# A change to a kernel

A Trainium2 kernel in raw Bass. Each change is traced through the code before it is run; then its result is given, and at the end why.

## The inputs

From the reference program:

~~~python
D_MODEL = 2048
BATCH = 1
SEQ = 512
DEPTH = 1
DEC_BATCH = 8
DEC_SEQ = 1
PAST_LEN = 4096
PAGE_SIZE = 128
SSD_HEADS = 16
SSD_HEAD_DIM = 64
SSD_WIDTH = SSD_HEADS * SSD_HEAD_DIM
SSD_GROUPS = 2
SSD_STATE = 128
SSD_CONV_DIM = SSD_WIDTH + 2 * SSD_GROUPS * SSD_STATE
GDN_HEADS = 8
GDN_HEAD_DIM = 128
GDN_WIDTH = GDN_HEADS * GDN_HEAD_DIM
GDN_CONV_DIM = 3 * GDN_WIDTH
MEM_TOKENS = 256
MEM_HEADS = 4
MEM_HEAD_DIM = 128
MEM_WIDTH = MEM_HEADS * MEM_HEAD_DIM
MIX_WIDTH = SSD_WIDTH + GDN_WIDTH + MEM_WIDTH
CONV_WIDTH = 4
CHUNK = 64
EPS = 1e-6
IN_SIZES = (SSD_CONV_DIM, SSD_HEADS, GDN_CONV_DIM, GDN_HEADS, GDN_HEADS, MEM_WIDTH, MIX_WIDTH)
IN_COLS = SSD_CONV_DIM + SSD_HEADS + GDN_CONV_DIM + 2 * GDN_HEADS + MEM_WIDTH + MIX_WIDTH
kernel_name = "hymba_ssd_gdn_memory_decoder_step"
~~~

The reference program's inputs, by name, type and shape:

~~~text
x_prompt: float32 [1, 512, 2048]
x_sample: float32 [8, 1, 2048]
mem_prompt: float32 [1, 256, 2048]
state_ssd_conv: float32 [1, 8, 3, 1536]
state_ssd: float32 [1, 8, 16, 64, 128]
state_gdn_conv: float32 [1, 8, 3, 3072]
state_gdn: float32 [1, 8, 8, 128, 128]
cache_mem_k: float32 [1, 8, 256, 4, 128]
cache_mem_v: float32 [1, 8, 256, 4, 128]
norm_w: float32 [1, 2048]
w_in: float32 [1, 2048, 7712]
ssd_conv_w: float32 [1, 4, 1536]
ssd_conv_b: float32 [1, 1536]
ssd_dt_bias: float32 [1, 16]
ssd_A_log: float32 [1, 16]
ssd_D: float32 [1, 16]
gdn_conv_w: float32 [1, 4, 3072]
gdn_dt_bias: float32 [1, 8]
gdn_A_log: float32 [1, 8]
mem_norm_w: float32 [1, 2048]
w_mem_kv: float32 [1, 2048, 1024]
mix_norm_w: float32 [1, 2560]
w_out: float32 [1, 2560, 2048]
final_norm_w: float32 [2048]
~~~

## The kernel

This version passes the check below. Parts that the changes do not touch are left out, as marked.

~~~python
from contextlib import ExitStack
import numpy as np
import concourse.bass as bass
from concourse import mybir
from concourse.alu_op_type import AluOpType as ALU
F32 = mybir.dt.float32
F32R = mybir.dt.float32r
BF16 = mybir.dt.bfloat16
BYTES = {F32: 4, F32R: 4, BF16: 2}
ACT = mybir.ActivationFunctionType
AX = mybir.AxisListType.X
P = 128
D = 2048
KT = D // P
SEQ = 512
DB = 8
NT = DB + SEQ
HALF = NT // 2
NC = SEQ // P
EPS = 1e-6
SSD_H, SSD_P, SSD_G, SSD_N = 16, 64, 2, 128
SSD_W = SSD_H * SSD_P
SSD_CONV = SSD_W + 2 * SSD_G * SSD_N
GDN_H = 8
GDN_W = GDN_H * P
GDN_CONV = 3 * GDN_W
MEM_T, MEM_H = 256, 4
MEM_W = MEM_H * P
MIX = SSD_W + GDN_W + MEM_W
ET = MIX // P
CW = 4
COL_DT = SSD_CONV
COL_QKV = COL_DT + SSD_H
COL_B = COL_QKV + GDN_CONV
COL_QM = COL_B + 2 * GDN_H
COL_Z = COL_QM + MEM_W
IN_COLS = COL_Z + MIX
N_SSD_T = SSD_CONV // P
N_GDN_T = GDN_CONV // P
NCONV = N_SSD_T + N_GDN_T
SM = SSD_H + 2 * GDN_H
UNIT = 1024
NRAW = 3
LEVELS = [1, 2, 4, 8, 16, 32, 64]
SLOT = [8 + e for e in range(8)] + [e - 8 for e in range(8, 16)] + list(range(16, 20))
TILES = [("ssd", i, P * i) for i in range(N_SSD_T)]
for _j in range(3):
    TILES.append(("gdn", _j * GDN_H, COL_QKV + P * _j * GDN_H))
TILES += [("qm", i, COL_QM + P * i) for i in range(MEM_H)]
for _h in range(1, GDN_H):
    for _j in range(3):
        TILES.append(("gdn", _j * GDN_H + _h, COL_QKV + P * (_j * GDN_H + _h)))
TILES += [("z", e, COL_Z + P * e) for e in range(ET)]
NTILE = len(TILES)
CONV_SEQ = [n for n, t in enumerate(TILES) if t[0] in ("ssd", "gdn")]
QM_SEQ = [n for n, t in enumerate(TILES) if t[0] == "qm"]
Z_SEQ = [n for n, t in enumerate(TILES) if t[0] == "z"]
FIN_V = 10
N_UNITS = KT + 2 * NTILE + KT * ET // 8
GSTEPS = 30
PAUSE = ("pause",)
PAUSES = {
    "ssdend": 1, "gdn 0": 1, "gdn 3": 1, "gdn 18": 1, "gdn 29": 8, "att 1": 1, "decssd": 1, "decssdy": 2,
    "decgdn 0": 1, "decgdn 1": 1, "decattp": 3, "decatty": 1, "decnorm": 1,
}
CARRY = 22
FIRST = 19
VEC_SIZES = (KT, KT, ET, NCONV * CW, N_SSD_T, SM, SM, SSD_H, SSD_H // 2)
NVEC = sum(VEC_SIZES)
GROUPS = {
    "setup_pe": [("small_ps", 1), ("small_done", 1), ("cum_done", 1)],
    "setup_act": [("a_done", 1), ("sp_exp", 1), ("sp_ln", 1), ("beta_done", 1), ("e_da_done", 1), ("e_cum_done", 1),
                  ("e_tot_done", 1), ("w_end_exp", 1)],
    "setup_dve": [("eps_set", 2), ("ident_r", 1), ("wsm_split", 2), ("hist_step", 5), ("small_copied", 1), ("sp_abs", 1),
                  ("sp_done", 1), ("da_done", 1), ("cum_copied", 2), ("w_end_diff", 1), ("row0", 2),
                  ("w_end_done", 1), ("masks_done", 1), ("mv_done", 2)],
    "norm_act": [("rstd_ln", 1), ("rstd", 1)],
    "ssd_pe": [("s_turned", 1), ("s_stateps", 1)],
    "ssd_act": [("s_bcopy", 2), ("s_exp", 4), ("s_ysq", 1), ("s_yln", 1), ("s_yr", 1)],
    "ssd_inter_dve": [("s_inter_read", 1), ("s_inter_add", 1)],
    "ssd_end_dve": [("s_intra_read", 1), ("s_state_new", 1), ("s_red", 1), ("s_y_normed", 1)],
    "gdn_pe": [("g_turned", 1), ("g_rows", 1), ("g_gram", 1), ("g_t0_ps", 1), ("g_tf_ps", 1), ("g_res_ps", 1),
               ("g_fix_ps", 1), ("g_wt_ps", 1), ("g_y_turned", 1)],
    "gdn_act": [("g_sq", 2), ("g_ln", 1), ("g_ea", 1), ("g_ke", 1), ("g_qrow", 1), ("g_exp", 2),
                ("g_tf", 1), ("g_wt", 1), ("g_vcopy", 4), ("g_ysq", 1), ("g_yln", 1), ("g_yr", 1),
                ("g_y_copied", 1)],
    "gdn_dve": [("g_rowx", 1), ("g_row", 1), ("g_col", 1), ("g_colt", 1), ("g_scaled", 3), ("g_sub", 2),
                ("g_qg", 1), ("g_nat", 1), ("g_attn", 1), ("g_tt0", 1), ("g_resx", 1), ("g_res", 1), ("g_ttf", 1),
                ("g_state", 4), ("g_y_ss", 1), ("g_y_scaled", 1)],
    "att_pe": [("a_scores", 1), ("a_turned", 1), ("a_y_ps", 1)],
    "att_act": [("a_exp", 1), ("a_pt", 1)],
    "att_dve": [("a_max", 1), ("a_nmax", 1)],
    "att_y_act": [("a_ysq", 1), ("a_yln", 1), ("a_yr", 1), ("a_y_copied", 1)],
    "att_y_dve": [("a_rec", 1), ("a_y_div", 1), ("a_y_ss", 1), ("a_y_scaled", 1)],
    "dec_pe": [("d_k_ps", 1), ("d_bb_ps", 2), ("d_ss_ps", 1), ("d_sc_ps", 8), ("d_pt_ps", 1), ("d_pv", 8),
               ("d_yt_ps", 1), ("d_yss", 1)],
    "dec_act": [("d_k", 1), ("d_bb", 4), ("d_sq", 2), ("d_ln", 2), ("d_g", 1), ("d_pexp", 1), ("d_yt", 1),
                ("y_dec_mem", 1), ("d_ysq", 1), ("d_yln", 2), ("d_yr", 1)],
    "dec_dve": [("d_wide", 2), ("d_dtx", 1), ("d_sqv", 1), ("d_sel", 2), ("d_kq", 2), ("d_qk", 2), ("d_qsel", 1), ("d_max", 1),
                ("d_nmax", 1), ("d_rec", 1), ("d_p", 1), ("d_psel", 1), ("d_ynorm", 1), ("dec_gated", 6)],
# ... lines 101 to 105 left out
GROUP_OF = {event: group for group, events in GROUPS.items() for event, _ in events}
def spread(main, side):
    out, done = [], 0
    for i, item in enumerate(main):
        out.append(item)
        upto = (i + 1) * len(side) // len(main)
        out += [s for s in side[done:upto] if s != PAUSE]
        done = upto
    return out
def paced(side):
    out = []
    for it in side:
        step = f"{it[0]} {it[-1]}" if it[0] in ("ssd", "gdn", "att", "atty", "decgdn") else it[0]
        out += [PAUSE] * PAUSES.get(step, 0) + [it]
    return out
def proj_items(first, last):
    out = []
    for n in range(first, last):
        for k in range(KT):
            out.append(("proj", n, k))
            if k in (1, 4, 6, 8, 10, 12) and n > 0:
                out.append(("post", n - 1, (1, 4, 6, 8, 10, 12).index(k)))
    return out
def timeline():
    items = [("const",)] + [("xsq", k) for k in range(KT)] + [("xrstd",)]
    items += [("xh", k) for k in range(8)] + spread(proj_items(0, 1)[:8], [("xh", k) for k in range(8, KT)]) + [("setup",)]
    items += proj_items(0, 1)[8:] + [("small",)]
    a, b = N_SSD_T, N_SSD_T + 3 + MEM_H
    msq = [("msq", k) for k in range(KT)]
    early = [PAUSE, ("smallturn",), PAUSE, PAUSE, ("smallpost",)] + msq[:4] + [("smallpost2",)] + msq[4:10]
    early += [("smallcum",), msq[10], ("smallend",)] + msq[11:] + [("mrstd",)] + [PAUSE] * 5 + [("mh", k) for k in range(KT)]
    items += spread(proj_items(1, 4), early)
    for it in proj_items(4, a):
        items.append(it)
        if it[0] == "proj" and it[2] % 8 == 7:
            items.append(("kv", 2 * (it[1] - 4) + it[2] // 8))
    items += [("kvout",)]
    side = [("ssd", c, s) for c in range(NC) for s in range(9)] + [("ssdend",)]
    start = proj_items(a, b)
    items += start[:FIRST] + spread(start[FIRST:], paced(side))
    for h in range(GDN_H):
        main = proj_items(b + 3 * h, b + 3 * (h + 1))
        before = [("gdn", h - 1, s) for s in range(CARRY, GSTEPS)] if h else []
        items += spread(main[:FIRST], paced(before)) + spread(main[FIRST:], paced([("gdn", h, s) for s in range(CARRY)]))
    late = [("gdn", GDN_H - 1, s) for s in range(CARRY, GSTEPS)]
    for h in range(MEM_H):
        for c in range(NC):
            late += [("att", h, c, 0), ("att", h, c, 1)]
            if c == 0 and h:
                late += [("atty", h - 1, 1)]
            late += [("att", h, c, 2)]
        late += [("atty", h, 0)]
    late += [("atty", MEM_H - 1, 1), ("decssd0",)]
    for g in range(SSD_G):
        late += [("decbc", g)]
        for i in range(4 * g, 4 * g + 4):
            late += [("decssd", i), ("decssdy", i)]
    late += [("decgdn0",)] + [("decgdn", h, s) for h in range(GDN_H) for s in range(2)]
    late += [("decattk", i) for i in range(DB)] + [("decatts",), ("decattp",)] + [("decattv", i) for i in range(DB)]
    late += [("decatty", 0), ("decatty", 1), ("decnorm",), ("decgate", 0), ("decgate", 1)]
    items += spread(proj_items(b + 3 * GDN_H, NTILE - 1), paced(late))
    items += spread(proj_items(NTILE - 1, NTILE), [("yhi", e) for e in range(ET - 4)])
    items += [("ylo", 0), ("ylo", 1), ("post", NTILE - 1, 0), ("ylo", 2), ("ylo", 3), ("out", 0, 0), ("post", NTILE - 1, 1),
              ("out", 0, 1), ("post", NTILE - 1, 2), ("out", 0, 2), ("decgate", 2), ("ylo", 4), ("ylo", 5)]
    items += spread([("out", 0, e) for e in (3, 4, 5)], [("yhi", e) for e in range(ET - 4, ET)])
    for n in range(KT):
        for e in range(ET):
            if n == 0 and e < 6:
                continue
            if n == 0:
                items.append(("ylo", e))
            items.append(("out", n, e))
            if n and e in (1, 4, 7, 10):
                items.append(("fin", n - 1, (1, 4, 7, 10).index(e)))
    items += [("fin", KT - 1, s) for s in range(4)] + [("final",)]
    return items
def ring_order(items):
    order = {}
    for it in items:
        if it[0] == "kv" or it[0] == "proj" and it[2] % 8 == 0 or it[0] == "out" and (ET * it[1] + it[2]) % 8 == 0:
            order[it] = len(order)
    return order
def build(nc, I, O):
    ctx = ExitStack()
    sems = {}
    def sem(name):
        name = GROUP_OF.get(name, name)
        if name not in sems:
            sems[name] = ctx.enter_context(nc.semaphore(name))
        return sems[name]
    def upto(name, times):
        group = GROUP_OF.get(name)
        if group is None:
            return sem(name), times
        before = 0
        for other, each in GROUPS[group]:
            if other == name:
                break
            before += each
        turn, place_in_turn = divmod(times - 1, each)
        return sem(name), turn * sum(n for _, n in GROUPS[group]) + before + place_in_turn + 1
    base = [16512]
    def at(name, shape, dt, offset):
        return nc.alloc_sbuf_tensor_at(name, shape, dt, offset=offset)
    def place(name, shape, dt=F32):
        t = at(name, shape, dt, base[0])
        base[0] += (int(np.prod(shape[1:])) * BYTES[dt] + 31) // 32 * 32
        return t
    class Region:
        def __init__(self, size):
            self.start, self.next, self.end = base[0], base[0], base[0] + size
            base[0] += (size + 31) // 32 * 32
        def reset(self, to=None):
            self.next = self.start if to is None else to
        def place(self, name, shape, dt=F32):
            t = at(name, shape, dt, self.next)
            self.next += (int(np.prod(shape[1:])) * BYTES[dt] + 31) // 32 * 32
            assert self.next <= self.end, name
            return t
# ... lines 225 to 229 left out
    raw = place("w_raw", [P, NRAW, UNIT])
    w_hi = place("w_hi", [P, 2, UNIT], F32R)
    w_lo = place("w_lo", [P, 2, UNIT], F32R)
# ... lines 233 to 283 left out
    m_sq = m_w
    masks_f = at("masks_f", [P, len(LEVELS), P], F32, r_y.start)
    sp_all = at("sp_all", [P, 6, 5, SM], F32, r_y.start + 2 * NT * 4)
    sp_t = [sp_all[:, i, :, :] for i in range(6)]
# ... lines 288 to 349 left out
    ps = ctx.enter_context(nc.psum_tensor("ps", [P, 8, 512], F32))
    side = [ps[:, 4 + i, :] for i in range(4)]
    def proj_ps(n):
        b = 2 * (n % 2)
        return ps[:, b:b + 2, 0:HALF]
    def halves(ap):
        return ap.rearrange("p (j t) -> p j t", j=2)
    def flat4(t):
        return t[:, :, :].rearrange("p c t -> p (c t)")
    def quad(ap):
        return ap.rearrange("p (c t) -> p c t", c=4)
    def heads(ap):
        if len(ap.shape) == 3:
            ap = ap.rearrange("p b q -> p (b q)")
        return ap.rearrange("p (h q) -> p h q", h=SSD_H)
    def along(ap, n):
        return ap.unsqueeze(len(ap.shape)).to_broadcast(list(ap.shape) + [n])
    def across(ap, m):
        return ap.unsqueeze(1).to_broadcast([ap.shape[0], m, ap.shape[1]])
    def chunk(c):
        return slice(DB + P * c, DB + P * c + P)
    items = timeline()
    ring = ring_order(items)
    def unit_of(it):
        if it[0] == "kv":
            return ring[it], 0
        if it[0] == "proj":
            return ring["proj", it[1], it[2] // 8 * 8], it[2] % 8
        m = ET * it[1] + it[2]
        return ring[("out",) + divmod(m // 8 * 8, ET)], m % 8
    def tile_units(n):
        return ring["proj", n, 8] + 1
    kv_units = ring["kv", KT - 1] + 1
    in_units = tile_units(NTILE - 1)
    conv_at = {n: i for i, n in enumerate(CONV_SEQ)}
    z_at = {n: i for i, n in enumerate(Z_SEQ)}
    block = ctx.enter_context(nc.Block())
    def conv_index(n):
        kind, i, _ = TILES[n]
        return i if kind == "ssd" else N_SSD_T + i
    @block.sync
    def _(spe):
        sources = {}
        for it, r in ring.items():
            if it[0] == "kv":
                sources[r] = I["w_mem"][it[1]]
            elif it[0] == "proj":
                sources[r] = I["w_in"][2 * it[1] + it[2] // 8]
            else:
                sources[r] = I["w_out"][(ET * it[1] + it[2]) // 8]
        def load_unit(r):
            if r >= N_UNITS:
                return
            if r >= NRAW:
                spe.wait_ge(*upto("w_hi_done", 2 * (r - NRAW + 1)))
                spe.wait_ge(*upto("w_lo_done", 2 * (r - NRAW + 1)))
            spe.dma_start(raw[:, r % NRAW, :], sources[r]).then_inc(sem(f"w_in{r % NRAW}"), 16)
        def load_residual(j):
            spe.dma_start(fin[:, 2 * j:2 * j + 2, :], I["x_t"][:, 2 * j:2 * j + 2, :]).then_inc(sem(f"res_in{j % 2}"), 16)
        for it in items:
            k = it[0]
            if k == "const":
                spe.dma_start(csts[:, :, :], I["csts"]).then_inc(sem("csts_in"), 16)
                for j in range(8):
                    spe.dma_start(x_t[:, 2 * j:2 * j + 2, :], I["x_t"][:, 2 * j:2 * j + 2, :]).then_inc(sem(f"x_in{j}"), 16)
                spe.dma_start(vecs[:, :], I["vecs"]).then_inc(sem("vecs_in"), 16)
                load_unit(0)
                spe.dma_start(ident_f, I["ident"]).then_inc(sem("ident_in"), 16)
                load_unit(1)
                spe.dma_start(wsm_raw[:, :, :], I["w_small"]).then_inc(sem("wsm_in"), 16)
                spe.dma_start(hist3[:, :, :, :], I["hist"]).then_inc(sem("hist_in"), 16)
                load_unit(2)
                spe.dma_start(mem_t[:, :, :], I["mem_t"][:, 0:KT // 2, :]).then_inc(sem("mem_in"), 16)
                spe.dma_start(mem_t2[:, :, :], I["mem_t"][:, KT // 2:, :]).then_inc(sem("mem2_in"), 16)
            elif k == "small":
                spe.wait_ge(*upto("x_w", KT))
                spe.dma_start(masks_f[:, :, :], I["masks"]).then_inc(sem("masks_in"), 16)
            elif k == "kvout":
                spe.wait_ge(*upto("mk_done", 2))
                spe.wait_ge(*upto("mv_done", 2))
                spe.dma_start(O["p_mem_k"], mk_t[:, :, :]).then_inc(sem("out_mk"), 16)
                spe.dma_start(O["p_mem_v"], mv[:, :, :]).then_inc(sem("out_mv"), 16)
            if it in ring:
                load_unit(ring[it] + NRAW)
            if k == "out" and it[1] == 0 and it[2] == ET - 1:
                spe.wait_ge(*upto("y_hi_done", ET))
                spe.wait_ge(*upto("y_lo_g", ET // 2))
                spe.wait_ge(*upto("y_lo_v", ET // 2))
                spe.dma_start(fin_w[:, :], I["final_w"]).then_inc(sem("fin_w_in"), 16)
                load_residual(0)
                load_residual(1)
            if k == "out" and it[2] == 12 and it[1] % 2 == 1 and it[1] <= KT - 5:
                spe.wait_ge(*upto("fin_added", it[1]))
                load_residual((it[1] + 3) // 2)
            if k == "final":
                for n in range(0, KT, 2):
                    spe.wait_ge(*upto("scaled_v" if n < FIN_V else "scaled_g", (n if n < FIN_V else n - FIN_V) + 2))
                    spe.dma_start(O["y_t"][:, n:n + 2, :], fin[:, n:n + 2, :]).then_inc(sem("out_y"), 16)
        spe.wait_ge(*upto("out_mk", 16))
        spe.wait_ge(*upto("out_mv", 16))
        spe.wait_ge(*upto("out_y", 16 * KT // 2))
        spe.wait_ge(*upto("out_tails", 32))
        spe.wait_ge(*upto("out_pssd", 16))
        spe.wait_ge(*upto("out_pgdn", 16 * GDN_H))
        for j in range(4):
            spe.wait_ge(sem(f"out_st{j}"), 16 * 4)
    @block.tensor
    def _(pe):
        mm = nc.tensor.matmul
        turn = nc.tensor.transpose
        def unit_ready(g):
            pe.wait_ge(*upto("w_hi_done", 2 * (g + 1)))
            pe.wait_ge(*upto("w_lo_done", 2 * (g + 1)))
        def one(out, lhs, rhs):
            return mm(out, lhs, rhs, start=True, stop=True)
        def ssd_intra(c, qd):
            pe.wait_ge(*upto("s_scores", 4 * c + qd + 1))
            if c > 0 and qd == 0:
                pe.wait_ge(*upto("s_inter_read", c))
            if c == 0 and qd == 0:
                pe.wait_ge(*upto("s_x_read", 3))
            for j in range(4):
                h = 4 * qd + j
                last = one(heads(ps[:, 4:6, :])[:, h, :], s_l[:, qd % 2, j, :], s_xdt[:, SSD_P * h:SSD_P * h + SSD_P])
            last.then_inc(sem("s_intra"), 1)
        def ssd_turn_y(c):
            pe.wait_ge(*upto("s_y_normed", c + 1))
            pe.wait_ge(*upto("s_state_new", c + 1))
            if c + 1 < NC:
                pe.wait_ge(*upto("s_bcopy", 2 * (c + 2)))
            for i in range(8):
                last = turn(ps[:, 6:8, :].rearrange("p b (i t) -> p (b i) t", i=4)[:, i, :], s_y[:, c % 2, P * i:P * i + P], ident)
            last.then_inc(sem("s_y_turned"), 1)
        for it in items:
            k = it[0]
            if k == "xsq" and it[1] % 2 == 1:
                kk = it[1]
                if kk == 1:
                    pe.wait_ge(*upto("csts_in", 16))
                pe.wait_ge(*upto("x_sq_sum", (kk + 1) // 2))
                for hf in range(2):
                    last = mm(side[hf][:, 0:HALF], ones, x_sq[kk // 2 % 2][:, 0, HALF * hf:HALF * hf + HALF], start=kk == 1, stop=kk == KT - 1)
                last.then_inc(sem("x_sq_used"), 1)
            elif k == "msq":
                kk = it[1]
                pe.wait_ge(*upto("m_sq", kk + 1))
                mm(side[1][:, 0:MEM_T], ones, m_sq[:, kk % 2, :], start=kk == 0, stop=kk == KT - 1).then_inc(sem("m_sq_used"), 1)
            elif k == "kv":
                kk = it[1]
                g = ring[it]
                unit_ready(g)
                if kk == 0:
                    pe.wait_ge(*upto("m_hi", KT))
                    pe.wait_ge(*upto("m_lo", KT))
                hi, lo = w_hi[:, g % 2, :], w_lo[:, g % 2, :]
                for h in range(MEM_H):
                    out = side[h // 2][:, MEM_T * (h % 2):MEM_T * (h % 2) + MEM_T]
                    cols = slice(P * h, P * h + P)
                    for j, (w, a) in enumerate(((hi, mem_hi), (hi, mem_lo), (lo, mem_hi))):
                        last = mm(out, w[:, cols], a[:, kk, :], start=(kk == 0 and j == 0 and h % 2 == 0),
# ... lines 510 to 525 left out
            elif k == "smallturn":
                pe.wait_ge(*upto("small_copied", 1))
                for t in range(5):
                    cols = chunk(t) if t < NC else slice(0, P)
                    last = turn(side[3][:, SM * t:SM * t + SM], sm_t[0:SM, cols], ident[0:SM, 0:SM])
                last.then_inc(sem("small_done"), 1)
            elif k == "smallcum":
# ... lines 533 to 535 left out
                one(side[2][:, P:2 * P], ones, rhs).then_inc(sem("cum_done"), 1)
            elif k == "proj":
                n, kk = it[1], it[2]
                g, b = unit_of(it)
                if b == 0:
                    unit_ready(g)
# ... lines 542 to 546 left out
                out = proj_ps(n)
                hi = w_hi[:, g % 2, P * b:P * b + P]
                lo = w_lo[:, g % 2, P * b:P * b + P]
                for j, (w, a) in enumerate(((hi, h_hi), (hi, h_lo), (lo, h_hi))):
                    for hf in range(2):
                        last = mm(out[:, hf, :], w, a[:, kk, HALF * hf:HALF * hf + HALF],
                                  start=(kk == 0 and j == 0), stop=(kk == KT - 1 and j == 2))
                if b == 7:
                    last.then_inc(sem("unit_used"), 1)
            elif k == "ssd":
                c, s = it[1], it[2]
                if s == 0:
# ... lines 559 to 858 left out
    def _(act):
        A = nc.scalar.activation
        def split_hi(g, piece):
            if g >= N_UNITS:
                return
            if piece == 0:
                act.wait_ge(sem(f"w_in{g % NRAW}"), 16 * (g // NRAW + 1))
                if g >= 2:
                    act.wait_ge(*upto("unit_used", g - 1))
            s = slice(512 * piece, 512 * piece + 512)
            A(w_hi[:, g % 2, s], raw[:, g % NRAW, s], ACT.Copy).then_inc(sem("w_hi_done"), 1)
        def state_load(i):
            if i >= 32:
# ... lines 872 to 887 left out
        def state_step(n):
            if 2 <= n < 18:
                state_store(*divmod(n - 2, 8))
            if n >= 3:
                state_load(n + 1)
        def state_store(kind, j):
            name = ("s_ssd", "s_gdn")[kind]
            act.wait_ge(*upto("d_new", 8 * kind + j + 1))
            act.dma_start(O[name][j], d_st[:, j % 4, :, :]).then_inc(sem(f"out_st{j % 4}"), 16)
        for it in items:
# ... lines 898 to 1047 left out
            elif k == "gdn":
# ... lines 1049 to 1109 left out
                elif s == 29:
# ... lines 1111 to 1113 left out
                    A(quad(y_raw[:, h, DB:NT]), quad(side[3]), ACT.Copy).then_inc(sem("g_y_copied"), 1)
            elif k == "att":
                h, c, s = it[1:]
                i = NC * h + c
# ... lines 1118 to 1133 left out
            elif k == "atty":
# ... lines 1135 to 1144 left out
                else:
                    act.wait_ge(*upto("a_y_turned", h + 1))
                    A(quad(y_raw[:, 16 + h, DB:NT]), quad(side[3]), ACT.Copy).then_inc(sem("a_y_copied"), 1)
            elif k == "decssd0":
                act.wait_ge(*upto("g_y_copied", GDN_H))
                act.wait_ge(*upto("g_y_turned", GDN_H))
                act.wait_ge(*upto("a_y_turned", MEM_H))
                act.wait_ge(*upto("d_k_ps", 1))
                A(d_k[:, 0:2, :, :].rearrange("p v t b -> p (v t b)"), side[0][:, 0:P], ACT.Copy).then_inc(sem("d_k"), 1)
            elif k == "decbc":
                g = it[1]
                act.wait_ge(*upto("d_bb_ps", g + 1))
# ... lines 1157 to 1161 left out
                A(d_bb[:, 1, :, :].rearrange("p b n -> p (b n)"), ps[:, 6:8, :].rearrange("p b q -> p (b q)"), ACT.Copy).then_inc(sem("d_bb"), 1)
            elif k == "decssd":
                state_step(it[1])
            elif k == "decgdn0":
# ... lines 1166 to 1172 left out
                A(d_g[:, :, :, :].rearrange("p a h b -> p (a h b)"), side[0][:, P:P + 192], ACT.Copy).then_inc(sem("d_g"), 1)
            elif k == "decgdn" and it[2] == 0:
                state_step(8 + it[1])
            elif k == "decattk":
# ... lines 1177 to 1181 left out
            elif k == "decattv":
                state_step(24 + it[1])
            elif k == "decatty" and it[1] == 0:
                act.wait_ge(*upto("d_pv", DB))
                A(d_p[0:pairs, 0, :], side[3][0:pairs, 0:P], ACT.Copy).then_inc(sem("d_yt"), 1)
            elif k == "decatty":
                act.wait_ge(*upto("d_yt_ps", 1))
                A(y_dec[:, 16:20, :], side[2][:, 0:pairs].rearrange("p (b h) -> p h b", h=MEM_H), ACT.Copy).then_inc(sem("y_dec_mem"), 1)
            elif k == "decnorm":
                act.wait_ge(*upto("y_dec_mem", 1))
                act.wait_ge(*upto("y_dec_ssd", 8))
# ... lines 1193 to 1200 left out
            elif k == "yhi":
                e = it[1]
                if e == 0:
                    for j in range(4):
                        act.wait_ge(sem(f"out_st{j}"), 16 * 4)
                if e in (0, 8, 16):
                    act.wait_ge(*upto("dec_gated", 2 * (e // 8 + 1)))
                act.wait_ge(*upto("z_gated", e + 1))
                A(y_hi[:, SLOT[e], :], y_raw[:, SLOT[e], :], ACT.Copy).then_inc(sem("y_hi_done"), 1)
            elif k == "out" and unit_of(it)[1] in (0, 3):
                g, b = unit_of(it)
                split_hi(g + 1, 0 if b == 0 else 1)
            elif k == "fin" and it[2] == 1:
                n = it[1]
                act.wait_ge(*upto("fin_added", n + 1))
                if n >= 2:
                    act.wait_ge(*upto("fin_acc", n - 1))
                A(fin_sq[:, n % 2, :], fin[:, n, :], ACT.Square).then_inc(sem("fin_sq"), 1)
            elif k == "fin" and it[2] == 2:
                n = it[1]
                act.wait_ge(*upto("fin_sq", n + 1))
                if n == 0:
                    act.wait_ge(*upto("fin_w_in", 16))
                A(fin[:, n, :], fin[:, n, :], ACT.Copy, scale=fin_w[:, n:n + 1]).then_inc(sem("fin_weighted"), 1)
            elif k == "final":
                act.wait_ge(*upto("fin_ss", 1))
                A(halves(fin_r[:, :]), ps[:, 4:6, 0:HALF], ACT.Ln, scale=1.0 / D, bias=eps[:, 0:1]).then_inc(sem("fin_ln"), 1)
                act.wait_ge(*upto("fin_ln", 1))
                A(fin_r[:, :], fin_r[:, :], ACT.Exp, scale=-0.5).then_inc(sem("fin_r"), 1)
    @block.vector
    def _(dve):
        V = nc.vector
        def split_lo(g, piece):
            if g >= N_UNITS:
                return
            dve.wait_ge(*upto("w_hi_done", 2 * g + piece + 1))
            s = slice(512 * piece, 512 * piece + 512)
            V.tensor_tensor(w_lo[:, g % 2, s], raw[:, g % NRAW, s], w_hi[:, g % 2, s].bitcast(F32), ALU.subtract).then_inc(sem("w_lo_done"), 1)
        def x_lo(kk):
            dve.wait_ge(*upto("x_hi", kk + 1))
            V.tensor_tensor(h_lo[:, kk, :], x_w[:, kk % 2, :], h_hi[:, kk, :].bitcast(F32), ALU.subtract).then_inc(sem("x_lo_v"), 1)
        def ssd_scores(c, qd):
            i = 4 * c + qd
            dve.wait_ge(*upto("s_exp", i + 1))
            if qd == 0:
                dve.wait_ge(*upto("s_bcopy", 2 * (c + 1)))
            V.tensor_tensor(s_l[:, i % 2, :, :], s_l[:, i % 2, :, :], across(s_cb[:, qd // 2, :], 4), ALU.mult).then_inc(sem("s_scores"), 1)
        for it in items:
            k = it[0]
            if k == "const":
                V.memset(eps[:, 0:1], EPS).then_inc(sem("eps_set"), 1)
                V.memset(eps[:, 1:2], 1.0).then_inc(sem("eps_set"), 1)
            elif k == "xsq" and it[1] % 2 == 1:
                kk = it[1]
                dve.wait_ge(*upto("x_sq", kk + 1))
                pair = x_sq[kk // 2 % 2]
                V.tensor_tensor(pair[:, 0, :], pair[:, 0, :], pair[:, 1, :], ALU.add).then_inc(sem("x_sq_sum"), 1)
            elif k == "xrstd":
                dve.wait_ge(*upto("ident_in", 16))
                V.tensor_copy(ident_r[:, :], ident_f).then_inc(sem("ident_r"), 1)
                split_lo(0, 0)
                split_lo(0, 1)
                split_lo(1, 0)
                split_lo(1, 1)
                dve.wait_ge(*upto("vecs_in", 16))
            elif k == "xh":
                kk = it[1]
# ... lines 1268 to 1274 left out
            elif k == "setup":
# ... lines 1276 to 1278 left out
                dve.wait_ge(*upto("wsm_split", 1))
                V.tensor_tensor(wsm_lo[:, :, :], wsm_raw[:, :, :], wsm_hi[:, :, :].bitcast(F32), ALU.subtract).then_inc(sem("wsm_split"), 1)
                dve.wait_ge(*upto("hist_in", 16))
                for j in range(3):
# ... lines 1283 to 1289 left out
            elif k == "mh":
# ... lines 1291 to 1296 left out
                V.scalar_tensor_tensor(m_w[:, kk % 2, :], src, mem_norm_w[:, kk:kk + 1], m_rstd[:, :], ALU.mult, ALU.mult).then_inc(sem("m_w"), 1)
            elif k == "kv":
                split_lo(ring[it] + 1, 0)
                split_lo(ring[it] + 1, 1)
            elif k == "kvout":
                dve.wait_ge(*upto("unit_used", kv_units))
# ... lines 1303 to 1307 left out
            elif k == "smallpost":
                dve.wait_ge(*upto("small_done", 1))
                x, b_cols = sp_t[4], slice(SSD_H, SSD_H + GDN_H)
                V.tensor_tensor(x, side[3][:, 0:5 * SM].rearrange("p (t s) -> p t s", t=5), across(sm_bias, 5), ALU.add).then_inc(sem("small_step"), 1)
                dve.wait_ge(*upto("small_step", 1))
# ... lines 1313 to 1315 left out
                dve.wait_ge(*upto("small_step", 3))
                V.scalar_tensor_tensor(sp_t[0], sp_t[3], 2.0, x, ALU.mult, ALU.subtract).then_inc(sem("small_step"), 1)
                dve.wait_ge(*upto("small_step", 4))
                V.tensor_scalar(sp_t[5], x, 0.0, None, ALU.max).then_inc(sem("sp_abs"), 1)
            elif k == "smallpost2":
# ... lines 1321 to 1334 left out
                dve.wait_ge(*upto("small_step", 10))
                V.tensor_tensor(sp_t[0], sp_t[0], sp_t[2], ALU.subtract).then_inc(sem("small_step"), 1)
                dve.wait_ge(*upto("small_step", 11))
                V.tensor_scalar(sp_t[4], e, 0.03, None, ALU.is_lt).then_inc(sem("small_step"), 1)
# ... lines 1339 to 1347 left out
            elif k == "smallend":
                b_cols = slice(SSD_H, SSD_H + GDN_H)
                dve.wait_ge(*upto("cum_done", 1))
                V.tensor_copy(cum[:, :, :].rearrange("p c h -> p (c h)"), side[2][:, 0:P]).then_inc(sem("cum_copied"), 1)
                V.tensor_copy(tot[:, :, :].rearrange("p c h -> p (c h)"), side[2][:, P:2 * P]).then_inc(sem("cum_copied"), 1)
                dve.wait_ge(*upto("cum_copied", 2))
                V.tensor_tensor(w_end[:, :, :], tot[:, :, 0:SSD_H], cum[:, :, 0:SSD_H], ALU.subtract).then_inc(sem("w_end_diff"), 1)
                gcum = cum[:, :, SSD_H + GDN_H:SM]
                V.tensor_tensor(row_a0[:, :, :], gcum, sp[:, 0:NC, b_cols], ALU.subtract).then_inc(sem("row0"), 1)
                V.tensor_scalar(row_q0[:, :, :], gcum, -0.5 * float(np.log(P)), None, ALU.add).then_inc(sem("row0"), 1)
                dve.wait_ge(*upto("w_end_exp", 1))
                V.tensor_tensor(w_end[:, :, :], w_end[:, :, :], sp[:, 0:NC, 0:SSD_H], ALU.mult).then_inc(sem("w_end_done"), 1)
                dve.wait_ge(*upto("masks_in", 16))
                V.tensor_copy(masks[:, :, :], masks_f[:, :, :]).then_inc(sem("masks_done"), 1)
            elif k == "proj" and it[2] % 8 in (2, 5):
                g, b = unit_of(it)
                if g:
# ... lines 1365 to 1393 left out
            elif k == "ssd":
# ... lines 1395 to 1419 left out
                if 2 <= s <= 5:
                    i = 4 * c + s - 2
                    dve.wait_ge(*upto("s_rows", i + 1))
                    if i >= 2:
                        dve.wait_ge(*upto("s_intra", i - 1))
                    V.tensor_tensor(s_l[:, i % 2, :, :], quad(side[3]), along(cum[:, c, 4 * (s - 2):4 * (s - 2) + 4], P), ALU.subtract).then_inc(sem("s_sub"), 1)
                if s == 6:
                    dve.wait_ge(*upto("s_intra", 4 * (c + 1)))
# ... lines 1428 to 1448 left out
            elif k == "gdn":
                h, s = it[1], it[2]
                gc = SSD_H + GDN_H + h
                if s == 0:
# ... lines 1453 to 1458 left out
                    V.scalar_tensor_tensor(g_row[:, 1, :], lq, -0.5, row_q0[:, :, h], ALU.mult, ALU.add).then_inc(sem("g_row"), 1)
                    V.scalar_tensor_tensor(g_s[:, 2, 0:4], lk, -0.5, cum[:, :, gc], ALU.mult, ALU.subtract).then_inc(sem("g_col"), 1)
                    dve.wait_ge(*upto("g_col", h + 1))
                    V.tensor_tensor(g_s[:, 4, 0:4], g_s[:, 2, 0:4], tot[:, :, gc], ALU.add).then_inc(sem("g_colt"), 1)
# ... lines 1463 to 1495 left out
                elif s == 17:
                    dve.wait_ge(*upto("g_res_ps", h + 1))
                    if h:
                        dve.wait_ge(*upto("g_y_turned", h))
                    V.tensor_tensor(g_res[:, :, :], quad(side[1]), g_tf[:, :, :], ALU.subtract).then_inc(sem("g_resx"), 1)
                    dve.wait_ge(*upto("g_resx", h + 1))
                    V.tensor_tensor(g_res[:, :, :], g_res[:, :, :], across(ident, NC), ALU.add).then_inc(sem("g_res"), 1)
# ... lines 1503 to 1530 left out
            elif k == "atty" and it[2] == 0:
# ... lines 1532 to 1545 left out
                V.tensor_tensor(a_y[:, :, :], a_y[:, :, :], along(att_s[:, 6, cols], P), ALU.mult).then_inc(sem("a_y_scaled"), 1)
            elif k == "decssd0":
                dve.wait_ge(*upto("g_y_turned", GDN_H))
                dve.wait_ge(*upto("a_y_turned", MEM_H))
# ... lines 1550 to 1554 left out
                V.tensor_tensor(d_k[:, 2, :, :], d_k[:, 0, :, :], dec[:, 0:8, :], ALU.mult).then_inc(sem("d_dtx"), 1)
            elif k == "decssdy":
                i = it[1]
                st = d_st[:, i % 4, :, :]
# ... lines 1559 to 1571 left out
            elif k == "decgdn0":
# ... lines 1573 to 1585 left out
                V.tensor_copy(q_sel[:, 0:pairs * pairs:pairs + 1].rearrange("p (b h) -> p h b", h=MEM_H), dec[:, NCONV:NCONV + MEM_H, :]).then_inc(sem("d_qsel"), 1)
            elif k == "decgdn" and it[2] == 0:
                h = it[1]
                ks = side[1][:, 0:2 * DB].rearrange("p (b j) -> p b j", j=2)
# ... lines 1590 to 1595 left out
                dve.wait_ge(*upto("d_ks_read", 2 * h + 2))
                V.tensor_tensor(d_v[:, 0, :], dec[:, N_SSD_T + 2 * GDN_H + h, :], d_v[:, 0, :], ALU.subtract).then_inc(sem("d_vsub"), 1)
                dve.wait_ge(*upto("d_vsub", h + 1))
                V.tensor_tensor(d_v[:, 2, :], d_v[:, 0, :], bt, ALU.mult).then_inc(sem("d_vn"), 1)
# ... lines 1600 to 1602 left out
                V.tensor_tensor(y_dec[:, 8 + h, :], d_v[:, 3, :], d_v[:, 1, :], ALU.add).then_inc(sem("y_dec_gdn"), 1)
            elif k == "decgdn":
                h = it[1]
                st = d_st[:, h % 4, :, :]
# ... lines 1607 to 1614 left out
            elif k == "decatts":
# ... lines 1616 to 1622 left out
                V.tensor_scalar(d_p[0:pairs, :, :], d_p[0:pairs, :, :], d_sv[0:pairs, 3:4], None, ALU.mult).then_inc(sem("d_p"), 1)
            elif k == "decattp":
                dve.wait_ge(*upto("d_pt_ps", 1))
                dve.wait_ge(*upto("sel_zero", 2))
                V.tensor_copy(p_sel[:, :, 0:pairs * pairs:pairs + 1], side[2][:, 0:2 * pairs].rearrange("p (m i) -> p m i", m=2)).then_inc(sem("d_psel"), 1)
            elif k == "decnorm":
                dve.wait_ge(*upto("d_yr", 1))
                V.tensor_tensor(y_dec[:, :, :], y_dec[:, :, :], d_n[:, 1, :, :], ALU.mult).then_inc(sem("d_ynorm"), 1)
            elif k == "decgate":
                part = it[1]
                e0, e1 = ((0, 8), (8, 16), (16, 20))[part]
                dve.wait_ge(*upto("z_dec", e1))
                dve.wait_ge(*upto("d_ynorm", 1))
                V.tensor_tensor(y_dec[:, e0:e1, :], y_dec[:, e0:e1, :], z_dec[:, e0:e1, :], ALU.mult).then_inc(sem("dec_gated"), 1)
                dve.wait_ge(*upto("dec_gated", 2 * part + 1))
                V.tensor_tensor(y_raw[:, SLOT[e0]:SLOT[e0] + e1 - e0, 0:DB], y_dec[:, e0:e1, :], along(mix_w[:, e0:e1], DB), ALU.mult).then_inc(sem("dec_gated"), 1)
            elif k == "ylo" and it[1] % 2 == 1:
                e = it[1]
                if e == 1:
                    dve.wait_ge(*upto("unit_used", in_units))
                dve.wait_ge(*upto("y_hi_done", e + 1))
                V.tensor_tensor(y_lo[:, SLOT[e], :], y_raw[:, SLOT[e], :], y_hi[:, SLOT[e], :].bitcast(F32), ALU.subtract).then_inc(sem("y_lo_v"), 1)
            elif k == "out" and unit_of(it)[1] in (2, 5):
                g, b = unit_of(it)
                split_lo(g + 1, 0 if b == 2 else 1)
            elif k == "fin" and it[2] == 0:
                n = it[1]
                if (ET * (n + 1)) % 8 == 0:
                    dve.wait_ge(*upto("unit_used", in_units + ET * (n + 1) // 8))
                else:
                    dve.wait_ge(*upto("out_ps", n // 2 + 1))
                if n % 2 == 0:
                    dve.wait_ge(sem(f"res_in{n // 2 % 2}"), 16 * (n // 4 + 1))
                V.tensor_tensor(halves(fin[:, n, :]), proj_ps(NTILE + n), halves(fin[:, n, :]), ALU.add).then_inc(sem("fin_added"), 1)
            elif k == "final":
                dve.wait_ge(*upto("fin_r", 1))
                for n in range(FIN_V):
                    V.tensor_tensor(fin[:, n, :], fin[:, n, :], fin_r[:, :], ALU.mult).then_inc(sem("scaled_v"), 1)
    @block.gpsimd
    def _(pool):
        G = nc.gpsimd
        for it in items:
            k = it[0]
            if k == "xh" and it[1] % 2 == 0:
                kk = it[1]
                pool.wait_ge(*upto("x_hi", kk + 1))
                G.tensor_tensor(h_lo[:, kk, :], x_w[:, 0, :], h_hi[:, kk, :].bitcast(F32), ALU.subtract).then_inc(sem("x_lo_g"), 1)
            elif k == "mh":
                kk = it[1]
                pool.wait_ge(*upto("m_hi", kk + 1))
                G.tensor_tensor(mem_lo[:, kk, :], m_w[:, kk % 2, :], mem_hi[:, kk, :].bitcast(F32), ALU.subtract).then_inc(sem("m_lo"), 1)
            elif k == "post":
                n, s = it[1], it[2]
                kind, i, _ = TILES[n]
                if kind in ("ssd", "gdn") and s == 1:
                    ci, sq = conv_index(n), conv_at[n]
                    if sq == 0:
                        pool.wait_ge(*upto("hist_step", 5))
                        G.tensor_copy(hist3[:, :, :, 0], hist3[:, :, :, 1]).then_inc(sem("hist_moved"), 1)
                        pool.wait_ge(*upto("hist_moved", 1))
                        G.tensor_copy(hist3[:, :, :, 1], hist3[:, :, :, 2]).then_inc(sem("hist_moved"), 1)
                        pool.wait_ge(*upto("hist_moved", 2))
                    pool.wait_ge(*upto("conv_u", sq + 1))
                    G.tensor_copy(tails[:, ci, :], conv_u[:, sq % 2, NT - 3:NT]).then_inc(sem("tail_done"), 1)
                    G.tensor_copy(hist3[:, ci, :, 2], conv_u[:, sq % 2, 0:DB]).then_inc(sem("tail_done"), 1)
                    if sq == NCONV - 1:
                        pool.wait_ge(*upto("tail_done", 2 * NCONV))
                        pool.dma_start(O["tails"], tails[:, :, :]).then_inc(sem("out_tails"), 16)
                        pool.dma_start(O["hist"], hist3[:, :, :, :]).then_inc(sem("out_tails"), 16)
                elif kind == "z" and s == 1:
                    zi, e = z_at[n], i
                    pool.wait_ge(*upto("tile_read", n + 1))
                    G.tensor_copy(z_dec[:, e, :], conv_a[:, zi % 2, 0:DB]).then_inc(sem("z_dec"), 1)
            elif k == "ssd" and 2 <= it[2] <= 5:
                i = 4 * it[1] + it[2] - 2
                pool.wait_ge(*upto("s_sub", i + 1))
                G.affine_select(out=s_l[:, i % 2, :, :], in_=s_l[:, i % 2, :, :], compare_op=ALU.is_ge, fill=-1e30, base=0,
                                pattern=[[0, 4], [1, P]], channel_multiplier=-1).then_inc(sem("s_masked"), 1)
            elif k == "gdn" and it[2] == 1:
                h = it[1]
                for j, (e, first) in enumerate(((g_e1, -1), (g_e2, 0))):
                    pool.wait_ge(*upto("g_sub", 2 * h + j + 1))
                    G.affine_select(out=e[:, :, :], in_=e[:, :, :], compare_op=ALU.is_ge, fill=-1e30, base=first,
                                    pattern=[[0, NC], [1, P]], channel_multiplier=-1).then_inc(sem("g_masked"), 1)
            elif k == "gdn" and 2 <= it[2] < 14 and it[2] % 2 == 0:
                h, s = it[1], it[2]
                if s == 2:
# ... lines 1710 to 1712 left out
                for level in (0, 1) if s == 2 else (s // 2,):
# ... lines 1714 to 1720 left out
                    G.tensor_tensor(g_natm[level % 2][:, :, :], g_natf[:, :, :], across(masks[:, level, :], NC), ALU.mult).then_inc(sem("g_natm"), 1)
            elif k == "decssd":
                i = it[1]
                st = d_st[:, i % 4, :, :]
# ... lines 1725 to 1736 left out
            elif k == "decattk" and it[1] == 0:
                pool.wait_ge(*upto("d_new", 8 + GDN_H))
                G.memset(p_sel[:, :, :], 0.0).then_inc(sem("sel_zero"), 1)
            elif k == "decgdn" and it[2] == 0:
                h = it[1]
                st = d_st[:, h % 4, :, :]
# ... lines 1743 to 1746 left out
            elif k == "ylo" and it[1] % 2 == 0:
# ... lines 1748 to 1750 left out
                pool.wait_ge(*upto("y_hi_done", e + 1))
                G.tensor_tensor(y_lo[:, SLOT[e], :], y_raw[:, SLOT[e], :], y_hi[:, SLOT[e], :].bitcast(F32), ALU.subtract).then_inc(sem("y_lo_g"), 1)
            elif k == "fin" and it[2] == 3 and it[1] < KT - 1:
                n = it[1]
# ... lines 1755 to 1765 left out
def kernel(**inputs):
    import concourse.bacc as bacc
    from concourse.bass_utils import run_bass_kernel_spmd
    A = {k: np.asarray(v) for k, v in inputs.items()}
    def blocks_of(w):
        return w.reshape(-1, P, w.shape[1]).transpose(1, 0, 2)
# ... lines 1772 to 1815 left out
    I = {k: nc.dram_tensor("in_" + k, v.shape, mybir.dt.from_np(v.dtype), kind="ExternalInput").ap() for k, v in ins.items()}
    O = {k: nc.dram_tensor("out_" + k, s, F32, kind="ExternalOutput").ap() for k, s in outs.items()}
# ... lines 1818 to 1833 left out
~~~

## The check

Each version is built for the chip and then run in the instruction-level simulator with its race detector on. The run must end, and the outputs must be finite and agree with the reference within bounds. A version can fail by a data race, a semaphore race, a deadlock, NaN or inf, wrong values, a read of memory that it has not written, or a refusal by the build. The simulator fills memory that was never written with NaN and refuses most reads of bytes that still belong to an earlier tile.

## Change 1, to the kernel above

~~~diff
--- before.py
+++ after.py
@@ -34,7 +34,6 @@
 COL_B = COL_QKV + GDN_CONV
 COL_QM = COL_B + 2 * GDN_H
 COL_Z = COL_QM + MEM_W
-IN_COLS = COL_Z + MIX
 N_SSD_T = SSD_CONV // P
 N_GDN_T = GDN_CONV // P
 NCONV = N_SSD_T + N_GDN_T
@@ -60,10 +59,11 @@
 GSTEPS = 30
 PAUSE = ("pause",)
 PAUSES = {
-    "ssdend": 1, "gdn 0": 1, "gdn 3": 1, "gdn 18": 1, "gdn 29": 8, "att 1": 1, "decssd": 1, "decssdy": 2,
-    "decgdn 0": 1, "decgdn 1": 1, "decattp": 3, "decatty": 1, "decnorm": 1,
+    "ssd 1": 1, "ssdend": 1, "gdn 0": 1, "gdn 3": 2, "gdn 18": 1, "gdn 22": 1, "gdn 29": 8, "att 1": 1, "decssd0": 3,
+    "decbc": 1, "decssd": 1, "decssdy": 3, "decgdn 0": 1, "decattp": 6, "decatty": 1, "decnorm": 1,
 }
-CARRY = 22
+CARRY = 20
+POOL_TILES = (12, 50)
 FIRST = 19
 VEC_SIZES = (KT, KT, ET, NCONV * CW, N_SSD_T, SM, SM, SSD_H, SSD_H // 2)
 NVEC = sum(VEC_SIZES)
@@ -381,6 +381,11 @@
         return ring["proj", n, 8] + 1
     kv_units = ring["kv", KT - 1] + 1
     in_units = tile_units(NTILE - 1)
+    pool_units = range(ring["proj", POOL_TILES[0], 0], ring["proj", POOL_TILES[1], 0])
+    def low_part(g, pieces):
+        if g in pool_units:
+            return sem("w_lo_pool"), 2 * (g - pool_units[0]) + pieces
+        return sem("w_lo_done"), 2 * (g - (len(pool_units) if g > pool_units[-1] else 0)) + pieces
     conv_at = {n: i for i, n in enumerate(CONV_SEQ)}
     z_at = {n: i for i, n in enumerate(Z_SEQ)}
     block = ctx.enter_context(nc.Block())
@@ -402,7 +407,7 @@
                 return
             if r >= NRAW:
                 spe.wait_ge(*upto("w_hi_done", 2 * (r - NRAW + 1)))
-                spe.wait_ge(*upto("w_lo_done", 2 * (r - NRAW + 1)))
+                spe.wait_ge(*low_part(r - NRAW, 2))
             spe.dma_start(raw[:, r % NRAW, :], sources[r]).then_inc(sem(f"w_in{r % NRAW}"), 16)
         def load_residual(j):
             spe.dma_start(fin[:, 2 * j:2 * j + 2, :], I["x_t"][:, 2 * j:2 * j + 2, :]).then_inc(sem(f"res_in{j % 2}"), 16)
@@ -459,7 +464,7 @@
         turn = nc.tensor.transpose
         def unit_ready(g):
             pe.wait_ge(*upto("w_hi_done", 2 * (g + 1)))
-            pe.wait_ge(*upto("w_lo_done", 2 * (g + 1)))
+            pe.wait_ge(*low_part(g, 2))
         def one(out, lhs, rhs):
             return mm(out, lhs, rhs, start=True, stop=True)
         def ssd_intra(c, qd):
@@ -1231,7 +1236,7 @@
     def _(dve):
         V = nc.vector
         def split_lo(g, piece):
-            if g >= N_UNITS:
+            if g >= N_UNITS or g in pool_units:
                 return
             dve.wait_ge(*upto("w_hi_done", 2 * g + piece + 1))
             s = slice(512 * piece, 512 * piece + 512)
@@ -1661,8 +1666,20 @@
     @block.gpsimd
     def _(pool):
         G = nc.gpsimd
+        def split_lo(g, piece):
+            if g not in pool_units:
+                return
+            pool.wait_ge(*upto("w_hi_done", 2 * g + piece + 1))
+            s = slice(512 * piece, 512 * piece + 512)
+            G.tensor_tensor(w_lo[:, g % 2, s], raw[:, g % NRAW, s], w_hi[:, g % 2, s].bitcast(F32), ALU.subtract).then_inc(sem("w_lo_pool"), 1)
         for it in items:
             k = it[0]
+            if k == "proj" and it[2] % 8 in (1, 4):
+                g, b = unit_of(it)
+                split_lo(g + 1, 0 if b == 1 else 1)
+            elif k == "kv":
+                split_lo(ring[it] + 1, 0)
+                split_lo(ring[it] + 1, 1)
             if k == "xh" and it[1] % 2 == 0:
                 kk = it[1]
                 pool.wait_ge(*upto("x_hi", kk + 1))
~~~

### Trace

1. The hunks in diff order.
- `IN_COLS = COL_Z + MIX` is removed.
- `PAUSES` gets new counts, `CARRY` goes from 22 to 20, and `POOL_TILES = (12, 50)` is new.
- `pool_units` and `low_part` are new, on semaphores `w_lo_pool` and `w_lo_done`.
- In sync, `load_unit` waits on `low_part(r - NRAW, 2)` before refilling `raw`.
- In tensor, `unit_ready` waits on `low_part(g, 2)`.
- In vector, `split_lo` skips units in `pool_units`.
- GpSimd gets its own `split_lo` into `w_lo[:, g % 2]`, called at `proj` positions 1 and 4 and at every `kv`.

2. `IN_COLS`: no printed line reads it. The host part (1772 to 1815) is partly left out, so a use there is open. Column starts come from `COL_*`, which remain.

3. Unit numbers. `N_SSD_T` = 12, `N_GDN_T` = 24. `TILES` holds 12 ssd, 3 gdn (12 to 14), 4 qm (15 to 18), 21 gdn (19 to 39) and 20 z (40 to 59). Tiles 0 to 3 take ring entries 0 to 7. Tiles 4 to 11 take four each: tile 4 has proj 8, kv 9, proj 10, kv 11; tile 11 has 36 to 39, and kv 15 is 39. Tile 12 starts at 40, and tile 50 at 40 + 2*38 = 116. So `pool_units` is `range(40, 116)`, 76 units, with no kv entry inside.

4. Is every unit split exactly once?
- Unit 40: kv 15 has ring 39. GpSimd calls `split_lo(40, 0)` and `split_lo(40, 1)`; vector's call returns.
- Unit 41: GpSimd splits at unit 40, b = 1 and b = 4.
- Unit 80 is split during 79, and unit 115 during 114.
- Unit 116: GpSimd's call during 115 returns, as 116 is not in the range. Vector's proj branch fires at positions 2 and 5; its body after `if g:` is left out, but it served this unit before and the skip does not catch 116.
- Units 9 to 39 fail `g not in pool_units` on GpSimd and stay on vector.
The cover is complete.

5. Do the counts match? Vector makes 2 increments for each of units 0 to 39, reaching 80. `low_part(39, 2)` gives 80. `low_part(40, 2)` gives `w_lo_pool` >= 2, and unit 115 gives 2*75 + 2 = 152 = 2*76. Unit 116 gives 2*(116 - 76) + 2 = 82, which is vector's next pair. `g > pool_units[-1]` compares with 115, so no unit falls between branches. `low_part` bypasses `upto`; the printed groups do not contain `w_lo_done`, and lines 101 to 105 are left out. Each semaphore has one incrementing engine, so no other engine's increment can meet these waits.

6. Is the data ready when GpSimd reads it? It waits for `w_hi_done` >= 2g + piece + 1. ScalarE raised that after waiting for `w_in{g % NRAW}`, so both the `raw` half and the `w_hi` half have landed. For g = 40 piece 0 that is 81, unit 40's first increment. This closes the read side.

7. Can GpSimd overwrite `w_lo` while matmuls read it? Unit 42 reuses slot 0 from unit 40. ScalarE's `split_hi(42, 0)` waits for `unit_used` >= 41, posted by the last matmul of unit 40, before `w_hi_done` moves. The Trainium skill's TensorE page says matmuls complete in program order, so every reader of unit 40 is finished. The handovers hold too: unit 40 over vector's unit 38, and vector's 116 over GpSimd's 114, since PE waited for the earlier split before using the unit.

8. Can the `raw` refill race GpSimd? Loading r = 43 writes slot 1, which unit 40 used. Sync waits for `w_hi_done` >= 82 and `w_lo_pool` >= 2. For r = 119 it waits for 116's parts at `w_lo_done` >= 82. Both readers are covered.

9. Is the new instruction legal? It subtracts an F32 view from F32 and writes F32R, all in SBUF, starting at partition 0. The same form is already on this engine for `h_lo` with `x_lo_g`. No PSUM operand appears. The neighbours on GpSimd (`affine_select`, the tail copies, `g_natm`) do not read `w_lo`, so the engine's missing barrier between cores has nothing to bite on.

10. Does the longer GpSimd queue close a cycle? At unit g, b = 1, GpSimd needs `split_hi(g + 1, 0)`; for `out` units that sits at b = 0, and the proj position is left out. That split needs only PE's unit g - 1. PE needs the result at the start of unit g + 1, which is later. Sync's load at the start of unit g needs low parts of g, split during g - 1. The second half is at b = 4, also before the next unit. No backward edge shows.

11. `CARRY` = 20: do the steps keep their order? Head h - 1 steps 20 to 29 all go into `main[:FIRST]` of head h, before its step 0. The paced list is 10 steps + 1 + 8 pauses = 19 over 19 items: step 20 follows item 0, step 21 follows item 1, both ahead of the first `post` at item 2, and step 29 follows the last. So the v tile's `post` still comes after steps 20 and 21.

12. The other part has 20 steps + 4 pauses = 24 over 47 items, formerly 22 + 3 = 25. Before relative item 43 (the k tile's last `post`), 43*24//47 = 21 entries give 17 steps; formerly 22 entries gave 19. Would a `post` wait for step 17 or 18 of the head before? The post bodies on ScalarE and vector are left out; the printed GpSimd part waits for `hist_step`, `hist_moved`, `conv_u`, `tail_done` and `tile_read`, none of them a step of the head before. This stays open, with no printed cycle.

13. The late list: the last head 19, att 64, atty 8, and the decode entries 113, in all 204 over 16*22 = 352 items. The decode names match `PAUSES` keys through `it[0]`. `decgate` 1 lands at item 351, within tile 58, while its `z_dec` 16 comes from tile 55's `post` during tile 56. `atty` 3 finishes near item 157, ahead of tile 56's `post` at 308 onward. Both hold.

14. Dropping vector's `w_hi_done` waits for units 40 to 115 also drops order that came with them, and PE no longer learns vector's progress from `w_lo_done`. Is that order used? Printed accesses name their own events: `s_sub` waits for `s_rows` and `s_intra`, `g_resx` for `g_res_ps` and `g_y_turned`, `ssd_turn_y` for `s_y_normed` and `s_state_new`. The unprinted steps might lean on it; nothing printed does.

15. One more semaphore, `w_lo_pool`, is created lazily like the others. The total cannot be formed from the printed lines.

16. Weighing. The riskiest new access is GpSimd's write of `w_lo[:, g % 2]`, closed by `w_hi_done` behind `unit_used`; the offsets at 40 and 116 agree by count. What remains is possible only: a race from lost incidental ordering, or a wait that the new pacing turns backwards. The forecast is a pass.

Verdict before the run: it passes the check (chance of passing: 80 in 100).

### Result

The version passed the check.

## Why change 1 passed

A near version deadlocked:

~~~text
DeadlockException: Deadlock detected!
simulate(): machine quiescent with 10 timeline(s) still parked — deadlock:
  Core 0: PL waits for ACT, ACT waits for PE, PE waits for PL.
  Core 0: PL is stuck at I-16351 (TensorTensor, kernel.py:1674): w_hi_done (Sem118) is 87 and must be >= 88. ACT I-12192 (Activation, kernel.py:874) would add 1, but comes 6 instructions after I-12184, where ACT is stuck; 264 more instructions would add to it.
  Core 0: ACT is stuck at I-12184 (Activation, kernel.py:1026): ssd_pe (Sem157) is 0 and must be >= 1. PE I-2599 (Matmult, kernel.py:469) would add 1, but comes 19 instructions after I-2578, where PE is stuck; 7 more instructions would add to it.
[cut]
~~~

From that version to this one:

~~~diff
--- before.py
+++ after.py
@@ -60,8 +60,8 @@
 PAUSE = ("pause",)
 PAUSES = {
-    "ssdend": 1, "gdn 0": 1, "gdn 3": 1, "gdn 18": 1, "gdn 29": 8, "att 1": 1, "decssd": 1, "decssdy": 2,
-    "decgdn 0": 1, "decgdn 1": 1, "decattp": 3, "decatty": 1, "decnorm": 1,
+    "ssd 1": 1, "ssdend": 1, "gdn 0": 1, "gdn 3": 2, "gdn 18": 1, "gdn 22": 1, "gdn 29": 8, "att 1": 1, "decssd0": 3,
+    "decbc": 1, "decssd": 1, "decssdy": 3, "decgdn 0": 1, "decattp": 6, "decatty": 1, "decnorm": 1,
 }
-CARRY = 22
+CARRY = 20
 POOL_TILES = (12, 50)
 FIRST = 19
@@ -1678,4 +1678,7 @@
                 g, b = unit_of(it)
                 split_lo(g + 1, 0 if b == 1 else 1)
+            elif k == "kv":
+                split_lo(ring[it] + 1, 0)
+                split_lo(ring[it] + 1, 1)
             if k == "xh" and it[1] % 2 == 0:
                 kk = it[1]
~~~

The easiest place to break was unit 40, the first in `pool_units`. The ring entry before it is kv 15 (39), not a `proj` entry, so only the added `elif k == "kv":` branch reaches `split_lo(40, 0)` and `split_lo(40, 1)`. Vector's own kv call returns at `g in pool_units`. Every later pool unit follows a `proj` unit, so `w_lo_pool` gets 2 × 76 = 152 increments, exactly what `low_part(115, 2)` asks.

The near version lacks that branch, so unit 40 is never split there and the semaphore stays 2 short. PE's wait for unit 40 (>= 2) is met by unit 41's increments. Its wait for unit 42 (>= 6) then needs unit 43's second piece. That is the instruction where PL is parked: `w_hi_done` >= 88 = 2·43 + 1 + 1, standing at 87. ACT, which would raise it, is parked earlier on `ssd_pe`, and PE comes to that increment only after its own wait. PE's wait value is not printed, so unit 42 is the likely place.

The rule comes from the code: a wait on a cumulative count is met by its own unit's split only if every earlier unit has added its share. The pacing edits do not restore those two increments. With 150 of 152, unit 115 could not be met under any pacing.

The trace in hindsight. The forecast was right. Step 4 decided it with "Unit 40: kv 15 has ring 39"; step 5's 152 matches.

False:
- Step 10, "That split needs only PE's unit g - 1": it also waits on `w_in`, and the near run shows ACT parked on `ssd_pe` before unit 43's second piece.
- Step 12, "21 entries give 17 steps": 3 of the 21 are pauses, leaving 18 steps, 0 to 17.
- Step 13, "match `PAUSES` keys through `it[0]`": `decgdn` also uses `it[-1]`.

Steps 2, 4, 5, 10, 12, 14 and 15 rested partly on left-out lines. The pass settles for the simulator the pacing, the lost ordering, the semaphore total and the `IN_COLS` removal; it settles nothing about the chip.

To carry over. When a range of ring units moves to another engine under its own cumulative semaphore, check that the new engine has a split call at the entry just before the range, including when that entry is of another kind, and that increments equal the last wait.
